# A change to a kernel

A Trainium2 kernel in Tile. Each change is traced through the code before it is run; then its result is given, and at the end why.

## The inputs

From the reference program:

~~~python
D_MODEL = 1024
BATCH = 1
SEQ = 256
DEPTH = 2
GRID_W = 64
MEM_LEN = 256
HEAD_DIM = 64
Q_BLOCK = 128
ROPE_THETA = 10000.0
LN_EPS = 1e-5
RMS_EPS = 1e-6
NA_HEADS = 4
NA_ROWS = 8
NA_COLS = 16
GQA_HEADS = 8
GQA_KV_HEADS = 2
GQA_GROUP = GQA_HEADS // GQA_KV_HEADS
MLA_HEADS = 4
MLA_Q_RANK = 256
MLA_KV_RANK = 128
MLA_NOPE = 64
MLA_ROPE = 32
MLA_V = 64
N_BRANCH = 3
A_WIDTH = NA_HEADS * HEAD_DIM
B_WIDTH = GQA_HEADS * HEAD_DIM
C_WIDTH = MLA_HEADS * MLA_V
IN_SPLITS = (A_WIDTH, A_WIDTH, A_WIDTH,
             B_WIDTH, GQA_KV_HEADS * HEAD_DIM, GQA_KV_HEADS * HEAD_DIM,
             MLA_Q_RANK, MLA_KV_RANK, MLA_ROPE,
             N_BRANCH * D_MODEL)
IN_COLS = sum(IN_SPLITS)
MEM_HEADS = 4
MEM_HEAD_DIM = D_MODEL // MEM_HEADS
D_FF = ((8 * D_MODEL // 3 + 127) // 128) * 128
N_EXPERTS = 8
TOP_K = 2
N_DENSE = (DEPTH + 1) // 2
N_MOE = DEPTH // 2
ALPHA = (2 * DEPTH) ** 0.25
BETA = (8 * DEPTH) ** -0.25
ATT_HEADS = D_MODEL // HEAD_DIM
MAX_REACH = 2048
def setup_inputs(seed=0):
    out = dict(first_inputs(seed))
    for name, value in second_inputs(seed + 1).items():
        if name != "x":
            out[name + "_2"] = value
    return out
def setup_inputs(seed=0):
    import zlib
    import numpy as np
    out = dict(_drawn_inputs(seed))
    spreads = {}
    factors = {'na_rpb': 2.83,
     'gqa_q_norm': 8.0,
     'gqa_k_norm': 8.0,
     'mla_q_norm': 4.377,
     'mla_kv_norm': 3.814,
     'ssm_a_re_2': 200.0,
     'ssm_glu_b_2': 8.0,
     'ssm_a_im_2': 30.76,
     'ssm_log_dt_2': 34.648,
     'ssm_b_re_2': 42.792,
     'ssm_b_im_2': 42.856,
     'ssm_c_re_2': 43.44,
     'ssm_c_im_2': 42.568}
    for name, (base, spread) in spreads.items():
        noise = np.random.default_rng([zlib.crc32(name.encode()), seed]).standard_normal(out[name].shape)
        drawn = base * np.exp(spread * noise) if base else spread * noise
        out[name] = jnp.asarray(drawn.astype(out[name].dtype))
    for name, factor in factors.items():
        out[name] = (out[name] * factor).astype(out[name].dtype)
    return out
~~~

## The kernel

This version passes the check below. Parts that the changes do not touch are left out, as marked.

~~~python
import math
from contextlib import ExitStack, contextmanager, nullcontext
import numpy as np
import concourse.bass as bass
import concourse.tile as tile
from concourse import mybir
from concourse.bass import ds, ts
F32 = mybir.dt.float32
F32R = mybir.dt.float32r
I32 = mybir.dt.int32
BF16 = mybir.dt.bfloat16
AF = mybir.ActivationFunctionType
# ... lines 13 to 15 left out
P = 128
T = 256
D = 1024
DEPTH = 2
ALPHA = (2 * DEPTH) ** 0.25
LN_EPS = 1e-5
RMS_EPS = 1e-6
D_FF = 2816
NE = 8
NEG = -1e30
RAW, WHL, LNF = 6, 4, 2
QB = "naqk"
MSHARE, ESHARE = 0, 3
OSHARE = 0
PGA = False
PSIL = False
ESTEP = (2, 2, 2, 1, 6)
OPOOL = (1, 4)
SPARE = 4
BRO = (0, 2, 1)
# ... lines 36 to 41 stand in the diff
XR, RR = 4, 2
ER, EX, EL, EY = 3, 1, 5, 24
EARLY = ([(0, i) for i in range(4, 9)] + [(ER, i) for i in range(5)] + [(EL, 0), (EL, 1)],
# ... lines 45 to 50 stand in the diff
    return nc.vector
HT = 128
C_LNG, C_LNB = 0, 56
C_MQ, C_MKV = 112, 116
C_PRE = 118
C_PSC = 134
C_D, C_GB = 150, 154
C_N = 158
class Cat:
    def __init__(self, *xs):
        self.at = [(x, k) for x in xs for k in range(x[0].shape[1])]
    def __getitem__(self, i):
        return _CatPart(self, i)
class _CatPart:
    def __init__(self, cat, i):
        self.cat, self.i = cat, i
    def __getitem__(self, key):
        x, k = self.cat.at[key[1]]
        return x[self.i][(key[0], k) + tuple(key[2:])]
class Net:
    def __init__(self, ctx, tc, I):
        self.tc, self.nc, self.I = tc, tc.nc, I
        nc = self.nc
        E = ctx.enter_context
# ... lines 75 to 80 left out
        self.sm = E(tc.tile_pool(name="sm", bufs=2))
# ... lines 82 to 84 left out
        self.turn = self.share = self.spare = 0
        self.after = None
        self.step = None
        self.ring, self.ringat = None, -1
        self.cst = {}
        for n in ("ident", "pp"):
# ... lines 91 to 94 left out
        self.pp = self.cst["pp"]
    @contextmanager
    def phase(self, name):
        with self.tc.tile_pool(name=name, bufs=1, reuse_waits="tile") as p:
# ... lines 99 to 101 left out
    def mmps(self, name="ps", tag="ps"):
        return self.pm.tile([P, 512], F32, tag=tag, name=name, bufs={"ps": 3, "sc": 2, "pv": 1}[tag])
    def tps(self, name="tp"):
        return self.pt.tile([P, 512], F32, tag="tp", name=name)
    def bcast(self, row, n, tag, bufs=1):
        t = self.keep.tile([P, n], F32, tag=tag, name=tag, bufs=bufs)
        self.rowload(t, row)
        return t
    def rsqrt(self, out, var, n, eps, scale=1.0):
        v = self.nc.vector
        ve = self.sm.tile([P, n], F32, tag="rs_v", name="rs_v", bufs=3)
        t = self.sm.tile([P, n], F32, tag="rs_t", name="rs_t", bufs=3)
        v.tensor_scalar(ve, var, scale, eps, op0=ALU.mult, op1=ALU.add)
# ... lines 115 to 136 left out
    def wtile(self, src, name="w"):
# ... lines 138 to 145 left out
        after = None
        if self.spare or self.share and self.turn % self.share == 0:
            sub, after = nc.gpsimd, self.after if self.spare else None
            self.spare = max(0, self.spare - 1)
        queue = self.tc.issue_after(after.ins) if after else nullcontext()
        H = self.wh.tile([P, kb, n], F32R, tag="wh", name=f"{name}_h")
        L = self.wl.tile([P, kb, n], F32R, tag="wl", name=f"{name}_l")
        if isinstance(raw, list):
            parts = [(raw[a], a, a + 1) for a in range(kb)]
        else:
            step = max(1, 1024 // n)
            parts = [(raw[:, a:min(kb, a + step)], a, min(kb, a + step)) for a in range(0, kb, step)]
        for r, a, b in parts:
            nc.scalar.copy(H[:, a:b], r)
            with queue:
                sub.tensor_tensor(L[:, a:b], r, H[:, a:b].bitcast(F32), op=ALU.subtract)
        return H, L
    def split(self, src, H, L, scale=None):
        nc = self.nc
        if scale is None:
            ins = nc.scalar.copy(H, src)
            nc.vector.tensor_tensor(L, src, H.bitcast(F32), op=ALU.subtract)
        else:
            ins = nc.scalar.activation(H, src, AF.Copy, scale=scale)
            nc.vector.scalar_tensor_tensor(L, src, scale, H.bitcast(F32), op0=ALU.mult, op1=ALU.subtract)
        return ins
    def mm3(self, ps, sH, sL, mH, mL, first, last, skip=False):
        mm = self.nc.tensor.matmul
        mm(ps, sH, mH, start=first, stop=False, skip_group_check=skip)
        mm(ps, sL, mH, start=False, stop=False, skip_group_check=skip)
        mm(ps, sH, mL, start=False, stop=last, skip_group_check=skip)
    def xT(self, kb, tag, bufs=1):
# ... lines 178 to 180 left out
        H = pool.tile([P, kb, T], F32R, tag=tag + "h", name=tag + "h", bufs=bufs)
        L = pool.tile([P, kb, T], F32R, tag=tag + "l", name=tag + "l", bufs=bufs)
        return H, L
    def lin_tok(self, x, w, c0, n, evac, name="w", tag="ps", lag=False):
        xH, xL = x[0], x[1]
        kb = w.shape[0] // P
        steps = list(range(0, kb, 2))
        ps = [self.mmps(tag=tag) for _ in range(2)]
        tail = steps[-WHL:] if lag else []
        late = []
        def go(h, a, H, L):
            for k in range(a, min(kb, a + 2)):
                self.mm3(ps[h][:, :n], xH[:, k, ts(h, P)], xL[:, k, ts(h, P)], H[:, k - a], L[:, k - a],
                         k == 0, k == kb - 1)
        for a in steps:
            H, L = self.wtile(w[a * P:min(kb, a + 2) * P, c0:c0 + n], name)
            go(0, a, H, L)
            if a in tail:
                late.append((1, a, H, L))
            else:
                go(1, a, H, L)
        if lag:
            evac(0, ps[0][:, :n])
        for q in late:
            go(*q)
        for h in range(1 if lag else 0, 2):
            evac(h, ps[h][:, :n])
    def lin_tok_pair(self, x, w, evac):
        for c in range(2):
            self.lin_tok(x, w, 512 * c, 512, evac(c), name="wpo", tag=("ps", "sc")[c], lag=(c == 1))
    def lin_feat(self, x, w, c0, n, evac, name="w", tag="ps"):
        for c in range(0, n, 2 * P):
            ps = self.mmps(tag=tag)
            self.feat_mm(x, w, c0 + c, [ps[:, ts(i, T)] for i in range(2)], name, bank=True)
            for i in range(2):
                evac(c // P + i, ps[:, ts(i, T)])
    def feat_mm(self, x, w, c0, outs, name="w", bank=False):
        n = len(outs) - 1
        kb = w.shape[0] // P
        for a in range(0, kb, 4):
            b = min(kb, a + 4)
            H, L = self.wtile(w[a * P:b * P, c0:c0 + P * len(outs)], name)
# ... lines 223 to 226 left out
    def transpose_to(self, src, x, k0, half, nblk, gcol=None, bcol=None, scale=None):
        nc = self.nc
        xH, xL = x
        for a in range(0, nblk, 4):
# ... lines 231 to 237 left out
            if gcol is None:
                self.split(src3, hh, ll, scale)
            elif bcol is None:
                for k in range(a, b):
                    self.evacuated = self.split(src3[:, k - a], hh[:, k - a], ll[:, k - a], gcol[:, k:k + 1])
            else:
                f = self.sm.tile([P, 4, P], F32, tag="lnf", name="lnf", bufs=LNF)
                for k in range(a, b):
                    g, o = gcol[:, k:k + 1], bcol[:, k:k + 1]
                    if k - a < 3:
                        self.evacuated = nc.scalar.activation(f[:, k - a], src3[:, k - a], AF.Identity, scale=g,
# ... lines 249 to 252 left out
                nc.vector.tensor_tensor(ll, f[:, :b - a], hh.bitcast(F32), op=ALU.subtract)
# ... lines 254 to 256 left out
    def ln_stats(self, r, st=None):
        v = self.nc.vector
        mv = self.sm.tile([P, 2], F32, tag="ln_mv", name="ln_mv")
        rs = self.sm.tile([P, 1], F32, tag="ln_rs", name="ln_rs")
        nb = self.sm.tile([P, 1], F32, tag="ln_nb", name="ln_nb")
        if st is None:
            st = self.sm.tile([P, 2, 6], F32, tag="ln_st", name="ln_st")
# ... lines 264 to 268 left out
    def ln_scale(self, r, rs, nb):
        self.nc.scalar.activation(r[:, :512], r[:, :512], AF.Identity, scale=rs, bias=nb)
        self.nc.vector.tensor_scalar(r[:, 512:], r[:, 512:], rs, nb, op0=ALU.mult, op1=ALU.add)
    def layer_norm(self, r, idx, half, x):
        _, rs, nb = self.ln_stats(r)
        self.ln_scale(r, rs, nb)
        self.transpose_to(r, x, 0, half, 8, self.pp[:, C_LNG + 8 * idx:], self.pp[:, C_LNB + 8 * idx:])
# ... lines 276 to 284 left out
    def rowload(self, t, row):
        src = bass.AP(tensor=row.tensor, offset=row.offset, ap=[[0, P], [1, t.shape[-1]]])
        self.nc.sync.dma_start(t, src)
    def rtile(self):
        return self.keep.tile([P, D], F32, tag="rt", name="rt", bufs=2)
    def new_h(self):
        return [self.keep.tile([P, D], F32, tag=f"h{t}", name=f"h{t}", bufs=1) for t in range(2)]
# ... lines 292 to 301 left out
    def residual_sum(self, x, w, mid=None):
# ... lines 303 to 308 left out
        for c in range(2):
            self.lin_tok(x, w, c * 512, 512, evac(c), name="wres", lag=(c == 1))
# ... lines 311 to 321 left out
        ps = self.mmps("sc", "sc")
# ... lines 323 to 327 left out
    def att_probs(self, ps, scale, bias=None, pr=None):
# ... lines 329 to 331 left out
        mx = self.sm.tile([P, 2], F32, tag="mx", name="mx", bufs=4)
        ng = self.sm.tile([P, 2], F32, tag="ng", name="ng", bufs=4)
        sm = self.sm.tile([P, 2], F32, tag="sm", name="sm", bufs=4)
        src = ps.rearrange("p (i k) -> p i k", k=T)
        if bias is not None:
            for i in range(2):
                v.tensor_tensor_reduce(pr[:, i], src[:, i], bias[:, i], scale, -3e38, op0=ALU.add, op1=ALU.max,
                                       accum_out=mx[:, i:i + 1])
            src, scale = pr, 1.0
        else:
            v.tensor_reduce(mx, src, axis=AX.X, op=ALU.max)
        v.tensor_scalar(ng, mx, -scale, None, op0=ALU.mult)
        for i in range(2):
            nc.scalar.activation(pr[:, i], src[:, i], AF.Exp, scale=scale, bias=ng[:, i:i + 1],
                                 accum_out=sm[:, i:i + 1])
        v.reciprocal(sm, sm)
        for i in range(2):
            NRM(nc).tensor_scalar(pr[:, i], pr[:, i], sm[:, i:i + 1], None, op0=ALU.mult)
        return pr
    def att_pT(self, pr, causal=False):
# ... lines 352 to 357 left out
        if causal:
            nc.scalar.copy(pT[:, 0], tp[:, :T])
            nc.scalar.copy(pT[:, 1, P:], tp[:, T + P:])
        else:
            nc.scalar.copy(pT, tp.rearrange("p (k q) -> p k q", q=T))
        return pT
    def att_pv(self, vs, pTs, causal=False):
        ps = self.mmps("pv", "pv")
# ... lines 366 to 374 left out
    def rope(self, dst, src, cos, sin, half, tmp):
# ... lines 376 to 380 left out
        t1, t2 = tmp[:, 0], tmp[:, 1]
        v.tensor_tensor(t1, a, s, op=ALU.mult)
        v.tensor_tensor(t2, b, s, op=ALU.mult)
        v.tensor_tensor(dst[:, :, :half], a, c, op=ALU.mult)
        v.tensor_tensor(dst[:, :, half:], b, c, op=ALU.mult)
        v.tensor_tensor(dst[:, :, :half], dst[:, :, :half], t2, op=ALU.subtract)
# ... lines 387 to 392 left out
    def hybrid(self, x, l):
        nc, v, act = self.nc, self.nc.vector, self.act
        I = self.I
# ... lines 396 to 401 left out
        gn = self.sm.tile([P, 2, 64], F32, tag="gqan", name="gqan", bufs=1)
        for i, n in enumerate(("gqa_q_norm", "gqa_k_norm")):
            row = I[n][l]
            nc.sync.dma_start(gn[:, i], bass.AP(tensor=row.tensor, offset=row.offset, ap=[[0, P], [1, 64]]))
        z = [act.tile([P, 1440], F32, tag=f"z{t}", name=f"z{t}") for t in range(2)]
        def ev(c0, n):
            def f(t, ps):
                if n > 256:
                    nc.scalar.copy(z[t][:, c0:c0 + n // 2], ps[:, :n // 2])
                    nc.vector.tensor_copy(z[t][:, c0 + n // 2:c0 + n], ps[:, n // 2:])
                else:
                    nc.scalar.copy(z[t][:, c0:c0 + n], ps)
            return f
        self.lin_tok(x, w, 1536, 416, ev(1024, 416), name="wc")
        cx = self.xT(3, "cx")
        for t in range(2):
            cz = z[t][:, 1024:1408]
            ss = self.sm.tile([P, 2], F32, tag="css", name="css")
            rr = self.sm.tile([P, 2], F32, tag="crr", name="crr")
            sq = act.tile([P, 256], F32, tag="scrA", name="csq")
            nc.scalar.activation(sq, cz[:, :256], AF.Square, scale=1.0 / 16, accum_out=ss[:, 0:1])
            nc.scalar.activation(sq[:, :128], cz[:, 256:], AF.Square, scale=128 ** -0.5, accum_out=ss[:, 1:2])
# ... lines 424 to 426 left out
            self.transpose_to(cz, cx, 0, t, 2, gcol=self.pp[:, C_MQ + 2 * l:])
            self.transpose_to(cz[:, 256:], cx, 2, t, 1, gcol=self.pp[:, C_MKV + l:])
        qkT = act.tile([P, 4, T], F32, tag="naqk", name="naqk")
        self.lin_feat(x, w, 0, 512, lambda b, ps: nc.scalar.mul(qkT[:, b], ps, 0.125 if b < 2 else 1.0), name="wna")
# ... lines 431 to 433 left out
        def ev_q(t, ps):
            nc.scalar.copy(qc[t], ps.rearrange("p (h d) -> p h d", d=96))
        def ev_kv(t, ps):
            p4 = ps.rearrange("p (h c d) -> p h c d", c=2, d=64)
            nc.scalar.copy(kc[t][:, :, :64], p4[:, :, 0])
            nc.vector.tensor_copy(vc[t], p4[:, :, 1])
        self.lin_tok((cx[0][:, :2], cx[1][:, :2]), I["mla_w_uq"][l], 0, 384, ev_q, name="wuq")
        self.lin_tok((cx[0][:, 2:], cx[1][:, 2:]), I["mla_w_ukv"][l], 0, 512, ev_kv, name="wukv")
        qcT = act.tile([96, 4, T], F32, tag="qcT", name="qcT")
        kcT = act.tile([96, 4, T], F32, tag="kcT", name="kcT")
        for t in range(2):
# ... lines 445 to 449 left out
            for src, dst in ((qc[t], qcT), (kc[t], kcT)):
# ... lines 451 to 453 left out
                nc.scalar.copy(dst[:, :, ts(t, P)], tp[:96].rearrange("p (b q) -> p b q", q=P))
        self.lin_tok(x, w, 512, 512, ev(0, 512), name="wb")
        self.lin_tok(x, w, 1024, 512, ev(512, 512), name="wb")
        yT = self.xT(8, "x")
        def attend(pairs, y0, scale, bias=None):
            def finish(b, hs, pTs):
                o = self.att_pv([vv for _, _, vv in hs], pTs)
                self.split(o, yT[0][:, y0 + b], yT[1][:, y0 + b])
            for b, hs in enumerate(pairs):
                pTs = []
                for i, (q, k, _) in enumerate(hs):
                    pr = None
                    if bias is not None:
                        pr = act.tile([P, 2, T], F32, tag="pr", name="nab", bufs=4)
                        nc.sync.dma_start(pr, bias[2 * b + i].rearrange("(t q) k -> q t k", q=P))
                    pTs.append(self.att_pT(self.att_probs(self.att_scores([q], [k]), scale, pr, pr)))
                finish(b, hs, pTs)
# ... lines 471 to 476 left out
        attend(na, 0, 1.0, I["nab"][l])
        qb = act.tile([P, 4, T], F32, tag=QB, name="qb")
        kb = act.tile([P, T], F32, tag="kb", name="kb")
        for t in range(2):
            qk = z[t][:, 256:896].rearrange("p (h d) -> p h d", d=64)
            sq = act.tile([P, 10, 64], F32, tag="scrA", name="gsq")
            ss = self.sm.tile([P, 10], F32, tag="gss", name="gss")
            rr = self.sm.tile([P, 10], F32, tag="grr", name="grr")
            nc.scalar.activation(sq, qk, AF.Square)
# ... lines 486 to 496 left out
            nc.scalar.copy(qb[:, :, ts(t, P)], tp.rearrange("p (b q) -> p b q", q=P))
            tp = self.tps()
            nc.tensor.transpose(tp[:, :P], qr[:, 8:10, :].rearrange("p h d -> p (h d)"), self.ident)
            nc.scalar.copy(kb[:, ts(t, P)], tp[:, :P])
# ... lines 501 to 503 left out
        attend([[gq(2 * b), gq(2 * b + 1)] for b in range(4)], 2, 0.125)
        ml = [[(qcT[:, 2 * b + i], kcT[:, 2 * b + i], [vc[t][:, 2 * b + i] for t in range(2)]) for i in range(2)]
              for b in range(2)]
        attend(ml, 6, 96 ** -0.5)
        gt, mg, mx = {}, [], []
        def gates(br, c):
            for t in range(2):
                gt[br, c, t] = act.tile([P, 512], F32, tag=f"gt{t}", name=f"gt{t}", bufs=3)
            self.lin_tok(x, w, 1952 + 1024 * br + 512 * c, 512,
                         lambda t, ps: nc.scalar.activation(gt[br, c, t], ps, AF.Tanh, scale=0.5), name="wg")
        def project(br, nm, k0, kn, c):
# ... lines 515 to 521 left out
            self.lin_tok((yT[0][:, k0:k0 + kn], yT[1][:, k0:k0 + kn]), I[nm][l], 512 * c, 512, ev_p, name="wp")
# ... lines 523 to 530 left out
        for br in BRO:
# ... lines 532 to 534 left out
            for c in range(2):
                project(br, nm, k0, kn, c)
                if br == BRO[2]:
                    for t in range(2):
                        self.transpose_to(mg[t][:, ts(c, 512)], mx, 4 * c, t, 4, scale=0.5)
                more(1)
        return mx
    def mem_x(self, tag):
        x = self.xT(8, tag)
        m = self.act.tile([P, 2, D], F32, tag="mraw", name="mraw")
        self.nc.sync.dma_start(m, self.I["mem"].rearrange("(t p) c -> p t c", p=P))
        for t in range(2):
            self.transpose_to(m[:, t], x, 0, t, 8)
        return x
    def memory_k(self, l, memx, part):
        if part == 0:
            self.kmT = self.kvp.tile([P, 8, T], F32, tag="kmT", name="kmT")
# ... lines 552 to 576 stand in the diff
                for kb in range(2):
                    nc.tensor.matmul(ps[:, ts(j, T)], self.vm[:, kb, h * 256 + j * P:h * 256 + j * P + P],
                                     pTs[h][:, kb], start=(kb == 0), stop=(kb == 1))
            self.split(ps.rearrange("p (j q) -> p j q", q=T), yT[0][:, 2 * h:2 * h + 2], yT[1][:, 2 * h:2 * h + 2])
        return yT
    def ffn(self, x, l):
        nc, act = self.nc, self.act
        w = self.I["ffn_w_gu"][0]
        hid = self.xT(22, "hid")
        for c in range(11):
            pss = [self.mmps("gu"), self.mmps("gu", "sc")]
            for i in range(2):
                self.feat_mm(x, w, D_FF * i + 256 * c, [ps[:, ts(i, T)] for ps in pss], "wgu")
            for j, ps in enumerate(pss):
                s = self.sm.tile([P, T], F32, tag="sil", name="sil", bufs=2)
                nc.scalar.activation(s, ps[:, :T], AF.Silu)
                nc.vector.tensor_tensor(s, s, ps[:, T:], op=ALU.mult)
                self.split(s, hid[0][:, 2 * c + j], hid[1][:, 2 * c + j])
        return self.residual(hid, self.I["ffn_w_down"][0], 3 + 3 * l)
    def moe_setup(self, idx):
# ... lines 597 to 607 left out
        for i, c in enumerate((C_LNG, C_LNB)):
            col = self.pp[:, c + 8 * idx:c + 8 * idx + 8].unsqueeze(2).to_broadcast([P, 8, NE])
            v.tensor_tensor(self.rgb[:, :, i], rr, col, op=ALU.mult)
        ps = self.mmps("rsum", "pv")
# ... lines 612 to 616 left out
    def prefetch(self, part):
        nc, act = self.nc, self.act
        if part == 0:
# ... lines 620 to 626 left out
            room += [[self.sm.tile([P, 512], F32, tag="lnf", name="early", bufs=LNF) for _ in range(2)]]
# ... lines 628 to 631 left out
        for (e, i), t in zip(EARLY[part], room):
            c0, a = at[i]
            src = self.I["moe_w_gu"][0, e][a * P:(a + 2) * P, c0:c0 + 512]
            if isinstance(t, list):
# ... lines 636 to 642 left out
    def logits(self, r, c):
# ... lines 644 to 648 left out
        for t in range(2):
# ... lines 650 to 655 left out
            nc.scalar.copy(f[:, a:a + 4], tp.rearrange("p (k q) -> p k q", q=P))
# ... lines 657 to 660 left out
    def route(self, r):
# ... lines 662 to 669 left out
        for t in range(2):
            rs, nb = self.stats[t]
            c = self.sm.tile([P, NE], F32, tag="rlc", name="rlc")
# ... lines 673 to 687 left out
        ps = self.mmps("pos", "pv")
# ... lines 689 to 700 left out
    def gates(self):
# ... lines 702 to 707 left out
        v.tensor_tensor(self.gate, lg, mx.unsqueeze(2).to_broadcast(sh), op=ALU.subtract)
# ... lines 709 to 713 left out
    def experts(self, acc, base, pairs):
# ... lines 715 to 721 left out
        for e0 in pairs:
# ... lines 723 to 728 left out
            for f in range(8):
# ... lines 730 to 736 left out
                for i in range(2):
                    self.split(ps[:, ts(i, P)], xg[i][0][:, f], xg[i][1][:, f])
            for i in range(2):
                self.expert(e0 + i, xg[i], pt[:, :, i], acc)
    def expert(self, e, xg, pt, acc):
# ... lines 742 to 751 left out
        nc.scalar.copy(ps_, tp[:, :256].rearrange("p (t s) -> p t s", s=P))
        gs = self.sm.tile([P, 1], F32, tag="gslot", name="gslot", bufs=2)
        v.tensor_copy(gs, tp[:, 256:257])
        hid = [act.tile([P, 22, P], F32R, tag=f"eh{q}", name=f"eh{q}") for q in "hl"]
        for c in range(6):
            n = min(512, D_FF - 512 * c)
            pa, pg = self.mmps("ea"), self.mmps("eg", "sc")
            for ps, c0 in ((pa, 512 * c), (pg, D_FF + 512 * c)):
                for a in range(0, 8, 2):
                    H, L = self.wtile(wgu[a * P:(a + 2) * P, c0:c0 + n], "we")
# ... lines 762 to 767 left out
            if self.step and e in SSMAT and c in SSMC:
                self.step(ins)
# ... lines 770 to 773 left out
            self.split(tp[:, :n].rearrange("p (k t) -> p k t", t=P), hid[0][:, 4 * c:4 * c + nb],
                       hid[1][:, 4 * c:4 * c + nb])
        py = [self.mmps("ey"), self.mmps("ey", "sc")]
        for c in range(2):
            for a in range(0, 22, 2):
                H, L = self.wtile(wd[a * P:(a + 2) * P, ts(c, 512)], "wd")
# ... lines 780 to 783 left out
            self.split(py[c], yh, yl, gs)
# ... lines 785 to 789 left out
    def moe(self, x, w, idx, between, after):
# ... lines 791 to 802 left out
        hs = [self.keep.tile([P, 2, D], F32R, tag="x" + q, name="hs" + q, bufs=2) for q in "hl"]
# ... lines 804 to 807 left out
        for t in range(2):
            for c in range(2):
                sl = ts(c, 512)
                h = self.h[t][:, sl]
                with self.tc.issue_after(self.anchor.ins):
# ... lines 813 to 815 left out
                    self.split(h, self.hs[0][t][:, sl], self.hs[1][t][:, sl])
        with self.tc.issue_after(self.anchor.ins):
            self.gates()
        for t in range(2):
            nc.scalar.activation(self.h[t], self.h[t], AF.Copy, scale=ALPHA)
# ... lines 821 to 827 left out
        self.spare, self.after = SPARE, ins
        steps = between()
        self.step = lambda ins: self.behind(ins, steps)
# ... lines 831 to 833 left out
        self.share, self.step, self.after, self.ring = 0, None, None, None
# ... lines 835 to 838 left out
        for w, c0, a in after[:RAW]:
            src = w[a * P:(a + 2) * P, c0:c0 + 512]
            ahead[src.tensor.name, src.offset] = self.fetch(src, "we")
        n = nc.values_load(self.cmax[0:1, 0:1], min_val=0, max_val=T)
        with self.tc.If(n > P):
            main = self.rawpool, self.rawat
            self.rawpool, self.rawat = self.keep, dict(tag="rt", bufs=2)
# ... lines 846 to 853 left out
    def moe_norm(self, idx, l):
        nc, v, act = self.nc, self.nc.vector, self.act
        g, b = (act.tile([P, D], F32, tag=f"xg{q}", name=f"xg{q}", bufs=3) for q in "hl")
# ... lines 857 to 859 left out
        for i, c in enumerate((C_LNG, C_LNB)):
            v.tensor_tensor(gp[:, i], self.pp[:, c + 8 * idx:c + 8 * idx + 8],
                            self.pp[:, C_PRE + 8 * l:C_PRE + 8 * l + 8], op=ALU.mult)
# ... lines 863 to 871 left out
    def rms_scale(self, tmp, after):
# ... lines 873 to 875 left out
        ss = self.sm.tile([P, 2], F32, tag="pn_s", name="pn_s")
        rs = act.tile([P, 2], F32, name="pn_r")
        for t in range(2):
            with self.tc.issue_after(after.ins):
                nc.scalar.activation(self.rtile(), self.h[t], AF.Square, accum_out=ss[:, t:t + 1])
        self.rsqrt(rs, ss, 2, RMS_EPS, 1.0 / D)
        ps = self.tps("row")
# ... lines 883 to 886 left out
        row = act.tile([P, T], F32, name="rrow")
        nc.scalar.copy(row, ps[:, :T])
        return rs, row
    def post_norm(self, x, w, l, out=None):
# ... lines 891 to 893 left out
        ss = [self.sm.tile([P, 2], F32, tag="po_s", name="po_s") for t in range(2)]
        def ev(c):
            def f(t, ps):
                j = self.sm.tile([P, 512], F32, tag="lnf", name="sqj", bufs=LNF)
                nc.scalar.activation(j, ps, AF.Square, accum_out=ss[t][:, c:c + 1])
# ... lines 899 to 902 left out
                rs = self.sm.tile([P, 1], F32, tag="po_r", name="po_r")
                self.rsqrt(rs, ss[t][:, 0:1], 1, RMS_EPS, 1.0 / D)
# ... lines 905 to 912 left out
    def pre_norm(self, l):
        x = self.xT(8, "x")
        for t in range(2):
            self.transpose_to(self.h[t], x, 0, t, 8, self.pp[:, C_PRE + 8 * l:])
# ... lines 917 to 922 left out
    def exp_parts(self, x, n, name):
# ... lines 924 to 929 left out
        v.tensor_scalar(k, xx, math.log2(math.e), m, op0=ALU.mult, op1=ALU.add)
# ... lines 931 to 933 left out
        self.horner(q, f, [1.0 / math.factorial(i) for i in range(8, 0, -1)])
# ... lines 935 to 940 left out
    def ssm_prepare(self):
        nc, v, act = self.nc, self.nc.vector, self.act
        I = self.I
# ... lines 944 to 947 left out
        def tt(o, a, b, op):
            v.tensor_tensor(o, a, b, op=op)
            return o
# ... lines 951 to 956 left out
        tt(xr, ar, dt, ALU.mult)
        tt(th, ai, dt, ALU.mult)
# ... lines 959 to 963 left out
        tt(em, q, s, ALU.mult)
        v.tensor_scalar(s, s, -1.0, None, op0=ALU.add)
        tt(em, em, s, ALU.add)
# ... lines 967 to 970 left out
        c3 = 2 * math.pi - c1 - c2
        k, tr = small("ss_k"), small("ss_tr")
        v.tensor_scalar(k, th, 1 / (2 * math.pi), m, op0=ALU.mult, op1=ALU.add)
# ... lines 974 to 978 left out
        v.tensor_scalar(ph, tr, 1 / (2 * math.pi), 3072.0, op0=ALU.mult, op1=ALU.add)
# ... lines 980 to 983 left out
        v.tensor_scalar(pl, pl, 1 / (2 * math.pi), None, op0=ALU.mult)
# ... lines 985 to 987 left out
        tt(h2, hf, hf, ALU.mult)
        F = math.factorial
# ... lines 990 to 997 left out
        tt(re, re, ct, ALU.add)
        tt(im, im, self.decay, ALU.mult)
        yield
        nr, kr, ki = small("ss_nr"), small("ss_kr"), small("ss_ki")
        tt(nr, ar, ar, ALU.mult)
        tt(t1, ai, ai, ALU.mult)
        tt(nr, nr, t1, ALU.add)
        v.reciprocal(nr, nr)
        tt(kr, re, ar, ALU.mult)
        tt(t1, im, ai, ALU.mult)
        tt(kr, kr, t1, ALU.add)
        tt(kr, kr, nr, ALU.mult)
        tt(ki, im, ar, ALU.mult)
        tt(t1, re, ai, ALU.mult)
        tt(ki, ki, t1, ALU.subtract)
        tt(ki, ki, nr, ALU.mult)
        self.cmat = rot.tile([P, 2, 16, 32], F32, tag="ssck", name="ssck")
        for p0 in range(0, 16, 8):
            yield
            q8 = slice(p0, p0 + 8)
            B = [P, 8, 32]
# ... lines 1019 to 1023 left out
            c0, c1 = self.cmat[:, 0, q8], self.cmat[:, 1, q8]
            tt(c0, cm[0], krb, ALU.mult)
            tt(t5, cm[1], kib, ALU.mult)
            tt(c0, c0, t5, ALU.subtract)
            tt(t5, cm[0], kib, ALU.mult)
            tt(c1, cm[1], krb, ALU.mult)
            v.scalar_tensor_tensor(c1, c1, -1.0, t5, op0=ALU.mult, op1=ALU.subtract)
        W = HT + 1
        iot = act.tile([P, W], F32, tag="ssio", name="ssio")
        nc.sync.dma_start(iot, I["iota256"][:, :W])
        self.rot = rot.tile([P, 2, 16, W], F32, tag="rot", name="rot")
        for q4 in range(0, 16, 2):
            yield
            B = [P, 2, W]
            it = iot.unsqueeze(1).to_broadcast(B)
# ... lines 1039 to 1055 stand in the diff
    def ssm(self, u):
        nc, v, act = self.nc, self.nc.vector, self.act
        mm, g = nc.tensor.matmul, SSE(nc)
        NH = T // HT
        B = [P, 2 * NH, HT]
        zs = []
        for po in range(4):
            del zs[:]
            for pq in range(4):
                p = 4 * po + pq
                rows = slice(32 * pq, 32 * pq + 32)
                ps = self.mmps("bu", "sc")
                for j in range(2):
                    mm(ps[:, ts(j, T)], self.bmat[rows, po, j], u[rows, po], start=True, stop=True,
# ... lines 1070 to 1079 left out
                g.tensor_tensor(m1[:, 1], m1[:, 1], m2[:, 0], op=ALU.subtract)
                r = self.decay[:, p:p + 1].to_broadcast([P, HT])
                init = [0.0, 0.0]
                for h in range(NH):
                    if h:
                        ini = self.sm.tile([P, 2], F32, tag="sini", name="sini")
# ... lines 1086 to 1092 left out
                    for j in range(2):
                        v.tensor_tensor_scan(z[:, j, ts(h, HT)], r, m1[:, j, ts(h, HT)], init[j],
                                             op0=ALU.mult, op1=ALU.add)
                v.tensor_tensor(q1, qz, c, op=ALU.mult)
                g.tensor_tensor(q2, qz, s, op=ALU.mult)
                g.tensor_tensor(m1[:, 0], m1[:, 0], m2[:, 1], op=ALU.subtract)
                g.tensor_tensor(m1[:, 1], m1[:, 1], m2[:, 0], op=ALU.add)
                zs.append(m1)
                if pq < 3:
                    yield
            ps = self.mmps("sy", "pv")
            for j in range(2):
# ... lines 1105 to 1112 stand in the diff
        (self.nc.gpsimd if PSIL else self.nc.vector).tensor_tensor(dst, ps, row, op=ALU.mult)
        self.nc.scalar.activation(s, dst, AF.Tanh, scale=0.5)
        self.nc.vector.scalar_tensor_tensor(dst, s, 1.0, dst, op0=ALU.add, op1=ALU.mult)
    def causal_probs(self, pr, q, k, scale, bias):
        nc, v = self.nc, self.nc.vector
        ps = self.mmps("sc", "sc")
        nc.tensor.matmul(ps[:, :P], q[:, :P], k[:, :P], start=True, stop=True)
        nc.tensor.matmul(ps[:, P:3 * P], q[:, P:], k, start=True, stop=True)
        mx, ng, sm = (self.sm.tile([P, 2], F32, tag=n, name=n, bufs=4) for n in ("mx", "ng", "sm"))
        cols = [slice(0, P), slice(P, 3 * P)]
        parts = [pr[:, c] for c in cols]
        for i, c in enumerate(cols):
            v.tensor_tensor_reduce(pr[:, c], ps[:, c], bias[:, c], scale, -3e38, op0=ALU.add, op1=ALU.max,
                                   accum_out=mx[:, i:i + 1])
        v.tensor_scalar(ng, mx, -1.0, None, op0=ALU.mult)
        for i, a in enumerate(parts):
            nc.scalar.activation(a, a, AF.Exp, bias=ng[:, i:i + 1], accum_out=sm[:, i:i + 1])
        v.reciprocal(sm, sm)
        for i, a in enumerate(parts):
            nc.scalar.activation(a, a, AF.Copy, scale=sm[:, i:i + 1])
        return pr
    def causal_pT(self, pr):
# ... lines 1135 to 1138 left out
        self.nc.scalar.copy(pT, tp[:, :3 * P])
        return pT
    def causal_pv(self, vs, pTs):
        ps = self.mmps("pv", "pv")
# ... lines 1143 to 1147 left out
        return ps[:, :T]
    def even(self, x):
        nc, v, act = self.nc, self.nc.vector, self.act
        I = self.I
        w = I["even_w_in_2"][0]
        self.epool = act
        rs, row = self.rms_scale(("pT", 4), self.evacuated)
        re = self.load_tok("rope_e", pool=act)
        bias = act.tile([P, 3 * P], F32, name="dil_bias")
        nc.sync.dma_start(bias, I["dil_bias"])
        y = act.tile([P, 4, T], F32, tag="su", name="su")
        qkT = [act.tile([P, 8, T], F32, tag=n, name=n) for n in ("eqT", "ekT")]
# ... lines 1160 to 1166 stand in the diff
            z = [self.rtile(), self.rtile()]
            for c in range(2):
                self.lin_tok(x, w, D * i + 512 * c, 512, scaled(lambda t: z[t][:, ts(c, 512)]), name="weq")
                between[c]()
            for t in range(2):
                h3 = z[t].rearrange("p (h d) -> p h d", d=64)
                tmp = act.tile([P, 2, 16, 8], F32, tag="etmp", name="etmp")
                self.rope(h3[:, :, :16], h3[:, :, :16], re[:, t, :8], re[:, t, 8:], 8, tmp)
                for a in range(0, 8, 4):
                    tp = self.tps()
                    for b in range(4):
                        nc.tensor.transpose(tp[:, ts(b, P)], z[t][:, ts(a + b, P)], self.ident)
                    nc.scalar.copy(qkT[i][:, a:a + 4, ts(t, P)], tp.rearrange("p (b q) -> p b q", q=P))
        def gate(b, ps):
            ga[b] = act.tile([P, T], F32, tag="ega", name="ega", bufs=2)
            self.silu2(ga[b], ps, row)
        def attend(b):
            pr = self.rtile()
            pTs = [self.causal_pT(self.causal_probs(pr[:, 512 * i:512 * i + 3 * P],
                                                    *(a[64 * i:64 * i + 64, b] for a in qkT), 0.125, bias))
                   for i in range(2)]
            if b % 2 == 0:
                self.lin_feat(x, w, 3072 + P * b, 256, lambda i, ps: gate(b + i, ps), name="wega")
            o = self.causal_pv([[vv[:, t, 64 * (2 * b + i):64 * (2 * b + i) + 64] for t in range(2)]
                                for i in range(2)], pTs)
            m = self.sm.tile([P, T], F32, tag="sil", name="sil", bufs=2)
            (nc.gpsimd if PGA else v).tensor_tensor(m, o, ga[b], op=ALU.mult)
            self.split(m, mx[0][:, b], mx[1][:, b], 0.5)
        self.share, self.spare = ESHARE, 4
        with self.phase("ssm"):
            self.bmat = self.act.tile([P, 4, 2, P], F32, tag="ssb", name="ssb")
            nc.sync.dma_start(self.bmat, I["ssm_b"])
            pairs = self.ssm(y)
            def step(n):
                for _ in range(n):
                    next(pairs, None)
            def state():
                self.lin_feat(x, w, 4096, 512, lambda b, ps: v.tensor_tensor(y[:, b], ps, row, op=ALU.mult), name="weu")
            qk(0, [state, lambda: step(ESTEP[0])])
            qk(1, [lambda: step(ESTEP[0])] * 2)
# ... lines 1207 to 1229 stand in the diff
                s = self.sm.tile([P, T], F32, tag="sil", name="sil", bufs=2)
                nc.scalar.activation(s, ps, AF.Tanh, scale=0.5, bias=hb[:, b:b + 1])
                v.scalar_tensor_tensor(s, s, 1.0, y[:, b], op0=ALU.add, op1=ALU.mult)
                v.tensor_tensor(s, s, gs[:, b], op=ALU.mult)
                self.split(s, smx[0][:, b], smx[1][:, b], 0.125)
            for b in range(ESTEP[4], 8):
                attend(b)
            self.lin_feat(gx, I["ssm_glu_w_2"][0], 0, 512, glu, name="wglu")
            self.share = 0
            self.post_norm(Cat(mx, smx), I["even_w_out_2"][0], 0)
    def odd(self, x, out):
        nc, v, act = self.nc, self.nc.vector, self.act
        I = self.I
# ... lines 1243 to 1245 left out
        self.spare, self.share = SP[3], OSHARE
        rs, row = self.rms_scale(("pn", 5), self.evacuated)
# ... lines 1248 to 1250 left out
        def pool(b, ps):
# ... lines 1252 to 1255 left out
            v.tensor_tensor(u[:, Z:], ps, row, op=ALU.mult)
# ... lines 1257 to 1262 left out
            m = self.sm.tile([P, T], F32, tag="sil", name="pmx", bufs=2)
            v.scalar_tensor_tensor(m, cur[:, Z:], 1.0 / win, u[:, Z:], op0=ALU.mult, op1=ALU.subtract)
            v.tensor_tensor(m[:, :win], cur[:, Z:Z + win], inv[:, g, :win], op=ALU.mult)
            v.tensor_tensor(m[:, :win], m[:, :win], u[:, Z:Z + win], op=ALU.subtract)
            self.split(m, mixed[0][:, b], mixed[1][:, b])
        self.lin_feat(x, w, 0, 2048, pool, name="wou")
        gs = act.tile([P, 16, T], F32, tag="ogs", name="ogs")
        self.lin_feat(x, w, 2048, 2048, lambda b, ps: self.silu2(gs[:, b], ps, row), name="wog")
        yx = self.xT(16, "oy")
        for g in range(4):
            def ev(b, ps, g=g):
                b = 4 * g + b
                s = self.sm.tile([P, T], F32, tag="sil", name="sil", bufs=2)
                v.scalar_tensor_tensor(s, ps, self.pp[:, C_PSC + b:C_PSC + b + 1], gs[:, b],
                                       op0=ALU.mult, op1=ALU.mult)
                self.split(s, yx[0][:, b], yx[1][:, b], 0.5)
            self.lin_feat((mixed[0][:, 4 * g:4 * g + 4], mixed[1][:, 4 * g:4 * g + 4]), I["pool_w_2"][0, g], 0, 512,
                          ev, name="wpl")
        self.post_norm(yx, I["odd_w_out_2"][0], 1, out)
    def run(self, out):
        I = self.I
        with self.phase("kv") as self.kvp:
# ... lines 1285 to 1292 stand in the diff
                with self.phase(f"mem{l}"):
                    memx = self.mem_x("mem")
                    self.spare = SPW
                    x = self.residual(x, I["w_out"][l], 1 + 3 * l)
                    self.spare = 0
                    with self.phase("matt"):
# ... lines 1299 to 1314 stand in the diff
                self.moe(x, I["mem_wo"][1], 5, self.ssm_prepare, [(w, c, a) for c in (0, 512) for a in range(0, 8, 2)])
                x = self.moe_norm(6, 0)
            with self.phase("even"):
                self.even(x)
        with self.phase("odd"):
            self.odd(self.pre_norm(1), out)
def tile_kernel(tc, I, out):
    with ExitStack() as ctx:
        Net(ctx, tc, I).run(out)
def layout(inputs):
    f = np.float32
    a = {n: np.ascontiguousarray(v) for n, v in inputs.items()}
    I = {n: a[n] for n in (
        "w_in", "gqa_q_norm", "gqa_k_norm", "mla_w_uq", "mla_w_ukv", "w_proj_a", "w_proj_b", "w_proj_c", "w_out",
        "mem_wq", "mem_wkv", "mem_wo", "ffn_w_gu", "ffn_w_down", "moe_router", "moe_w_gu", "moe_w_down",
# ... lines 1330 to 1336 left out
    lng = np.concatenate([a["emb_ln_g"][None], a["ln_g"].reshape(6, D)])
    lnb = np.concatenate([a["emb_ln_b"][None], a["ln_b"].reshape(6, D)])
    I["lng"], I["lnb"] = lng, lnb
    I["pp"] = np.ascontiguousarray(np.concatenate([cols(v) for v in (
# ... lines 1341 to 1343 left out
    c0 = np.clip(c - 8, 0, 48)
    ok = (c[None, :] >= c0[:, None]) & (c[None, :] < c0[:, None] + 16)
# ... lines 1346 to 1373 left out
    mult = (dl <= 128).astype(int) + (dl % 4 == 0) + (dl % 16 == 0)
    mult = np.where(dl >= 0, mult, 0)
# ... lines 1376 to 1378 left out
    I["inv_count"] = np.broadcast_to(
        np.stack([1.0 / np.minimum(tt_ + 1, w) for w in (2, 4, 8, 16)]).astype(f), (P, 4, 16)).copy()
# ... lines 1381 to 1385 left out
    I["tri"] = np.broadcast_to(tri.reshape(-1), (P, 2 * NE * NE)).copy()
    I["iota128"] = np.broadcast_to(np.arange(P, dtype=f), (P, P)).copy()
    I["iota256"] = np.broadcast_to(np.arange(T, dtype=f), (P, T)).copy()
    return {n: np.ascontiguousarray(v) for n, v in I.items()}
def kernel(**inputs):
    import concourse.bacc as _bacc
    from concourse.bass_utils import run_bass_kernel_spmd as _run
    inputs = {n: np.asarray(v) for n, v in inputs.items()}
    nc = _bacc.Bacc("TRN2", target_bir_lowering=False, num_devices=1)
    arrays, I = {}, {}
    for n, v in layout(inputs).items():
        arrays[f"in_{n}_dram"] = v
        I[n] = nc.dram_tensor(f"in_{n}_dram", v.shape, mybir.dt.from_np(v.dtype), kind="ExternalInput").ap()
    out = nc.dram_tensor("out_0_dram", (1, T, D), F32, kind="ExternalOutput").ap()
# ... lines 1400 to 1403 left out
~~~

## The check

Each version is built for the chip and then run in the instruction-level simulator with its race detector on. The run must end, and the outputs must be finite and agree with the reference within bounds. A version can fail by a data race, a semaphore race, a deadlock, NaN or inf, wrong values, a read of memory that it has not written, or a refusal by the build. The simulator fills memory that was never written with NaN and refuses most reads of bytes that still belong to an earlier tile. Tile gives a tile its slot at its first write; tiles of one tag take their slots in the order in which the code first writes them, while other ready work may be reordered; a deadlock over slots is found when the kernel is built. The race detector takes semaphore waits and drains, with what follows from them, as order. Queue order serves between TensorE's matmuls and transposes, except in the row-tile case below; on another engine it does not order a compute instruction's write after an earlier compute instruction's read, whatever the distance. It also counts as data races, when nothing orders them, two engines on one PSUM bank and 32-partition quadrant, reads included; two matmuls from different row tiles of one tiling mode into one bank and quadrant; and two Pool instructions in which different Q7 cores both read or both write the same 16 partitions, the cores being counted from each operand's start partition. A wait on an engine's compute instruction covers its earlier compute instructions. Most reads of SBUF or PSUM bytes last written under another tensor's name are refused, padding included.

## Change 1, to the kernel above

~~~diff
--- before.py
+++ after.py
@@ -36,6 +36,11 @@
 SPW = 4
 ADDP = (1,)
 PQ1 = False
+V0, V1, V2, V3 = (0, 512), (512, 512), (512, 256), (768, 256)
+START = (0, 1, 2, 3)
+FILL = (((V0, V2), (V3,)), ((V0, V2), (V3,)), ((0, 1), (2, 3)))
+GXW = 1
+GSAT = (4, 5)
 SP = (4, 4, 4, 6)
 SSMAT = (1, 2, 3, 4, 5, 6, 7)
 SSMC = (1, 4)
@@ -45,6 +50,8 @@
          [(EX, 16), (EX, 17), (0, EY)])
 def AFF(nc):
     return nc.gpsimd
+def ROTE(nc):
+    return nc.vector
 def SSE(nc):
     return nc.gpsimd
 def NRM(nc):
@@ -552,25 +559,31 @@
         k = self.kmT
         self.lin_feat(memx, self.I["mem_wkv"][l], 256 * part, 256,
                       lambda b, ps: self.nc.scalar.copy(k[:, 2 * part + b], ps), name="wmk")
-    def memory_v(self, l, memx, c):
-        if c == 0:
+    def memory_v(self, l, memx, c0, n):
+        if c0 == 0:
             self.vm = self.kvp.tile([P, 2, D], F32, tag="vm", name="vm")
         vm = self.vm
-        self.lin_tok(memx, self.I["mem_wkv"][l], D + 512 * c, 512,
-                     lambda t, ps: self.nc.scalar.copy(vm[:, t, ts(c, 512)], ps), name="wmv")
+        self.lin_tok(memx, self.I["mem_wkv"][l], D + c0, n,
+                     lambda t, ps: self.nc.scalar.copy(vm[:, t, c0:c0 + n], ps), name="wmv")
+    def fill(self, memx, l, items, spare=0):
+        self.spare = spare
+        for i in items:
+            if isinstance(i, tuple):
+                self.memory_v(l, memx, *i)
+            else:
+                self.memory_k(l, memx, i)
+        self.spare = 0
     def memory_attention(self, x, l, memx):
         nc, act = self.nc, self.act
         I = self.I
-        self.spare = SP[0]
-        self.memory_v(l, memx, 0)
-        self.spare = 0
+        self.fill(memx, l, FILL[l][0], SP[0])
         qT = act.tile([P, 8, T], F32, tag="qmT", name="qmT")
         self.lin_feat(x, I["mem_wq"][l], 0, D, lambda b, ps: nc.scalar.copy(qT[:, b], ps), name="wmq")
         yT = self.xT(8, "x")
         pTs = [self.att_pT(self.att_probs(self.att_scores([qT[:, 2 * h + j] for j in range(2)],
                                                           [self.kmT[:, 2 * h + j] for j in range(2)]), 1.0 / 16))
                for h in range(4)]
-        self.memory_v(l, memx, 1)
+        self.fill(memx, l, FILL[l][1])
         for h in range(4):
             ps = self.mmps("pv", "pv")
             for j in range(2):
@@ -1039,17 +1052,19 @@
             phb, plb = (a[:, q4:q4 + 2].unsqueeze(2).to_broadcast(B) for a in (ph, pl))
             f = act.tile(B, F32, tag="ssc0", name="ssf")
             g = act.tile(B, F32, tag="ssc1", name="ssg")
-            tt(f, it, phb, ALU.mult)
-            v.tensor_scalar(g, f, m, -m, op0=ALU.add, op1=ALU.add)
-            tt(f, f, g, ALU.subtract)
-            tt(g, it, plb, ALU.mult)
-            tt(f, f, g, ALU.add)
+            rv = ROTE(nc)
+            rt = lambda o, a, b, op: rv.tensor_tensor(o, a, b, op=op)
+            rt(f, it, phb, ALU.mult)
+            rv.tensor_scalar(g, f, m, -m, op0=ALU.add, op1=ALU.add)
+            rt(f, f, g, ALU.subtract)
+            rt(g, it, plb, ALU.mult)
+            rt(f, f, g, ALU.add)
             for j, off in ((1, 0.0), (0, 0.25)):
                 if off:
-                    v.tensor_scalar(f, f, off, None, op0=ALU.add)
-                v.tensor_scalar(g, f, m, -m, op0=ALU.add, op1=ALU.add)
-                tt(g, f, g, ALU.subtract)
-                v.tensor_scalar(g, g, 0.4999999, -0.4999999, op0=ALU.min, op1=ALU.max)
+                    rv.tensor_scalar(f, f, off, None, op0=ALU.add)
+                rv.tensor_scalar(g, f, m, -m, op0=ALU.add, op1=ALU.add)
+                rt(g, f, g, ALU.subtract)
+                rv.tensor_scalar(g, g, 0.4999999, -0.4999999, op0=ALU.min, op1=ALU.max)
                 nc.scalar.activation(self.rot[:, j, q4:q4 + 2], g, AF.Sin, scale=2 * math.pi)
         self.nsin = rot.tile([P, 16], F32, name="nsin")
         v.tensor_scalar(self.nsin, self.rot[:, 1, :, HT], -1.0, None, op0=ALU.mult)
@@ -1105,8 +1120,14 @@
                 for pq in range(4):
                     mm(ps[32 * pq:32 * pq + 32, :T], self.cmat[:, j, 4 * po + pq], zs[pq][:, j],
                        start=(j == 0), stop=(j == 1), skip_group_check=True, tile_position=(0, 32 * pq))
-            v.scalar_tensor_tensor(u[:, po], u[:, po], self.pp[:, C_D + po:C_D + po + 1], ps[:, :T],
-                                   op0=ALU.mult, op1=ALU.add)
+            y = u[:, po]
+            v.scalar_tensor_tensor(y, y, self.pp[:, C_D + po:C_D + po + 1], ps[:, :T], op0=ALU.mult, op1=ALU.add)
+            t2 = self.sm.tile([P, T], F32, tag="sil", name="sg", bufs=2)
+            nc.scalar.activation(t2, y, AF.Square)
+            v.tensor_scalar(t2, t2, 0.044715, 1.0, op0=ALU.mult, op1=ALU.add)
+            v.tensor_tensor(t2, t2, y, op=ALU.mult)
+            nc.scalar.activation(t2, t2, AF.Tanh, scale=math.sqrt(2 / math.pi))
+            v.scalar_tensor_tensor(y, t2, 1.0, y, op0=ALU.add, op1=ALU.mult)
             yield
     def silu2(self, dst, ps, row):
         s = self.sm.tile([P, T], F32, tag="sil", name="sil", bufs=2)
@@ -1160,7 +1181,7 @@
         vv = act.tile([P, 2, D], F32, tag="ev", name="ev")
         gs = act.tile([P, 4, T], F32, tag="egs", name="egs")
         mx = self.xT(8, "x")
-        ga, done = {}, []
+        ga = {}
         def scaled(dst):
             return lambda t, ps: nc.scalar.activation(dst(t), ps, AF.Copy, scale=rs[:, t:t + 1])
         def qk(i, between):
@@ -1207,23 +1228,25 @@
             for c in range(2):
                 self.lin_tok(x, w, 2 * D + 512 * c, 512, scaled(lambda t: vv[:, t, ts(c, 512)]), name="wev")
                 step(ESTEP[1])
-            self.lin_feat(x, w, 4608, 512, lambda b, ps: self.silu2(gs[:, b], ps, row), name="wegs")
+            def gate_s(i):
+                self.lin_feat(x, w, 4608 + 256 * i, 256, lambda b, ps: self.silu2(gs[:, 2 * i + b], ps, row),
+                              name="wegs")
+            for i in range(2):
+                if GSAT[i] < 0:
+                    gate_s(i)
             step(ESTEP[2])
-            for b in range(8):
-                if b < ESTEP[4]:
-                    attend(b)
-                    step(ESTEP[3])
+            for b in range(ESTEP[4]):
+                attend(b)
+                for i in range(2):
+                    if GSAT[i] == b:
+                        gate_s(i)
+                step(ESTEP[3])
             step(16)
         with self.phase("glu"):
             smx = self.xT(4, "smx")
-            t2 = self.act.tile([P, 4, T], F32, tag="sg", name="sg")
-            nc.scalar.activation(t2, y, AF.Square)
-            v.tensor_scalar(t2, t2, 0.044715, 1.0, op0=ALU.mult, op1=ALU.add)
-            v.tensor_tensor(t2, t2, y, op=ALU.mult)
-            nc.scalar.activation(t2, t2, AF.Tanh, scale=math.sqrt(2 / math.pi))
-            v.scalar_tensor_tensor(y, t2, 1.0, y, op0=ALU.add, op1=ALU.mult)
             gx = self.xT(4, "sgx")
-            self.split(y, gx[0], gx[1], 0.5)
+            for b in range(0, 4, GXW):
+                self.split(y[:, b:b + GXW], gx[0][:, b:b + GXW], gx[1][:, b:b + GXW], 0.5)
             hb = self.sm.tile([P, 4], F32, tag="ghb", name="ghb", bufs=1)
             v.tensor_scalar(hb, self.pp[:, C_GB:C_GB + 4], 0.5, None, op0=ALU.mult)
             def glu(b, ps):
@@ -1285,8 +1308,7 @@
             with self.phase("start"):
                 memx = self.mem_x("x")
                 x = self.embed()
-                for i in range(4):
-                    self.memory_k(0, memx, i)
+                self.fill(memx, 0, START)
             for l in range(DEPTH):
                 with self.phase(f"hyb{l}"):
                     x = self.hybrid(x, l)
@@ -1299,16 +1321,10 @@
                         x = self.memory_attention(x, l, memx)
                     if l == 0:
                         x = self.residual(x, I["mem_wo"][l], 2)
-                        self.spare = SP[1]
-                        for i in range(2):
-                            self.memory_k(1, memx, i)
-                        self.spare = 0
+                        self.fill(memx, 1, FILL[2][0], SP[1])
                         with self.phase("ffn"):
                             x = self.ffn(x, l)
-                        self.spare = SP[2]
-                        for i in range(2, 4):
-                            self.memory_k(1, memx, i)
-                        self.spare = 0
+                        self.fill(memx, 1, FILL[2][1], SP[2])
         with self.phase("rot") as self.rotp:
             with self.phase("moe"):
                 w = I["even_w_in_2"][0]
~~~

### Trace

1. The hunks in order.
   - Constants: `V0..V3`, `START`, `FILL`, `GXW = 1`, `GSAT = (4, 5)`.
   - `ROTE` returns `nc.vector`.
   - `memory_v` takes `(c0, n)` and writes `vm[:, t, c0:c0 + n]` (PSUM tag `ps`). `fill` dispatches tuples to `memory_v`, integers to `memory_k`, and sets `self.spare`.
   - `memory_attention` calls `fill` twice.
   - `ssm_prepare` sends the rotation arithmetic through `rv`/`rt`, on tiles `ssc0` and `ssc1`.
   - `ssm` gains a GELU per `po`, in `t2`, `sm` pool, tag `sil`, bufs 2.
   - `even` drops `done`, moves the `wegs` projection into `gate_s(i)` among the `attend` calls, removes tile `sg`, and splits `y` into `gx` one block at a time.
   - `run` replaces loops of `memory_k` by `fill`.

2. The `FILL` indices. For l = 0, `FILL[0][0]` is `(V0, V2)` and `FILL[0][1]` is `(V3,)`, a one-element tuple, so the loop yields `(768, 256)` and not the integers 768 and 256. `FILL[1]` is the same. `FILL[2][0]` is `(0, 1)`, integers, reaching `memory_k(1, ...)`; `FILL[2][1]` gives parts 2 and 3. `START` gives parts 0 to 3 at layer 0. Does any column of `vm` stay unwritten? V0 writes 0:512, V2 writes 512:768, V3 writes 768:1024. The last read is h = 3, j = 1: columns 896:1024, inside V3. Each half t is written, because `evac` runs for h = 0 and 1. All 1024 columns have a writer under the one tile, since `c0 == 0` occurs once per layer and comes first.

3. Source columns. The weight slice starts at `D + c0`: 1024, 1536, 1792, with widths 512, 256, 256, ending at 2048. The old code covered 1024 to 2048 too. In `lin_tok` with n = 256, the matmul writes `ps[h][:, :256]` and `evac` reads the same 256 columns. `wtile` makes `[P, 2, 256]`; `step` is 1024 // 256 = 4, so there is one part, (0, 2). The 256 columns lie in one PSUM bank of 512 fp32, and the k = 0 matmul carries `start`. Nothing reads beyond what this call wrote.

4. `spare`. In the first `fill` it is 4: V0 has steps a = 0, 2, 4, 6, so four `wtile` calls use it up and V2 runs with 0. `self.after` is None in this stage, so `issue_after` is not entered. The subtraction on Pool reads `r` and `H` in SBUF and writes `L` in SBUF, which is legal; no PSUM operand is involved. After `fill` the value is 0, as it was after the old code's explicit reset. The second `fill` in `matt` sets 0 where 0 already stood. For `START` the initial value is 0 as well.

5. Could the reused `vm` slot block at layer 1? V0 at l = 1 is the first write of a new `vm` in a one-slot tag. The old `vm` was last read by layer 0's `pv` matmuls, which come earlier in the code and need nothing from layer 1. The release therefore arrives.

6. Rotation block. `rt` is `rv.tensor_tensor(o, a, b, op=op)` with `rv = nc.vector`, the same engine, operands and order as `tt`. The offset loop still goes j = 1 with 0.0, then j = 0 with 0.25. Instruction for instruction the block is unchanged.

7. GELU inside `ssm`. Question: does it change `u` before a reader that needs the old value? For po = 0 the matmuls read `u[rows, 0]` for pq = 0 to 3, all emitted before `y = u[:, 0]` is updated. For po = 1 they read `u[rows, 1]`, a different block; po = 3 likewise only block 3. The state projection writes all four blocks before the first `step`, since `between[0]` is `state`. No later reader wants the pre-GELU value: `glu` multiplies by `y[:, b]` after GELU in both versions, and `gx` splits after GELU.

8. The arithmetic. Square(y), times 0.044715 plus 1, times y, Tanh with scale sqrt(2/pi), then (t2 + 1) * y. This matches the removed lines, and the 0.5 remains in the split. The scalar/vector alternation on `t2` and `y` is a read-after-write chain across engines; Tile tracks each access and emits the waits. The in-place forms read and write identical ranges, so the VectorE warning on partially overlapping operands does not apply.

9. PSUM `sy` in tag `pv`, one slot: its only reader is still the `scalar_tensor_tensor` with one PSUM tensor input, as the Trainium skill's PSUM page allows at most one. The following five instructions touch only SBUF.

10. Can tag `sil`, two slots, deadlock? `t2` is allocated and last used with no `yield` between. The other `sil` tiles there (`silu2`'s s, `attend`'s m, `glu`'s s) are also finished before the next allocation. In the order b = 4: m is split, then `gate_s(0)` makes two s tiles, then a step may make `t2`. No tile's completion needs a later `sil` tile. All are `[P, T]`, so the tag does not grow.

11. Does the generator finish? Yields per po are 3 + 1 = 4, so 16 in all. Steps: 2 in `qk(0)`, 4 in `qk(1)`, 4 in the `wev` loop, 2, then 6 in the attend loop, making 18, plus `step(16)`. The po = 3 GELU is emitted before its sixteenth yield, inside phase `ssm`, before `glu` reads `y`.

12. `gs`. `GSAT[0] = 4` and `GSAT[1] = 5` are both below `ESTEP[4] = 6`, so both run. `gate_s(0)` takes columns 4608:4864 into gs blocks 0 and 1; `gate_s(1)` takes 4864:5120 into 2 and 3. `lin_feat` with n = 256 makes one trip with c // P + i = 0, 1. The lambda is called inside the call, so `i` is not stale. Outside `silu2`, the first reads are in `glu`, after both. The `ega` pair: at b = 4 `ga[4]` and `ga[5]` are created; `gate_s(0)` falls between their uses but takes no `ega` slot, so `ga[5]` survives for attend(5).

13. `done` has no reader in the whole printed body of `even`. Removing `sg` frees 4 KiB in phase `glu`. The new split runs b = 0, 1, 2, 3 with slices `b:b+1`, shapes `[P, 1, T]` on all operands; four trips cover `gx` fully before `lin_feat` consumes it.

14. Weighing. The riskiest new access is the in-place GELU on `u[:, po]` interleaved with later steps; step 7 closes it, as every matmul of a block precedes its update and other blocks are disjoint. Slot order in `sil`, column coverage of `vm` and both `gs` halves close too. The code left out around `wtile` and the pool choice in `xT` meets no new kind of call. The forecast is that the version passes.

Verdict before the run: it passes the check (chance of passing: 92 in 100).

### Result

The version passed the check.

## Why change 1 passed

A near version read memory that it had not written, or went out of bounds:

~~~text
RuntimeError: Attempt to read data for sbuf tensor egs_24474 (id: 4816) accessed memory that's potentially conflicting with
  - ehl_15428 (line 759, 
~~~

From that version to this one (the hunks that bear on the fault; 5 others are left out):

~~~diff
--- before.py
+++ after.py
@@ -30,5 +30,5 @@
 PGA = False
 PSIL = False
-ESTEP = (2, 2, 2, 1, 5)
+ESTEP = (2, 2, 2, 1, 6)
 OPOOL = (1, 4)
 SPARE = 4
~~~

The place most easily broken was `gs` (tag `egs`). `glu` reads `gs[:, b]` for b = 0 to 3, but each half is now written only when the attend loop reaches its trigger: `if GSAT[i] == b`, inside `for b in range(ESTEP[4])`. The sole other call needs `GSAT[i] < 0`.

With `GSAT = (4, 5)` and `ESTEP = (2, 2, 2, 1, 6)`, b runs 0 to 5. `gate_s(0)` at b = 4 writes blocks 0 and 1, and `gate_s(1)` at b = 5 writes blocks 2 and 3, all before phase `glu`.

The near version had 5 as the last entry. Its loop ended at b = 4 and `gate_s(1)` was never called. The remaining attends, `for b in range(ESTEP[4], 8)`, hold no `gate_s` call. Blocks 2 and 3 kept the bytes of an earlier expert tile. The message names `egs_24474` as read and `ehl_15428`, the `f"eh{q}"` tile, as the old owner. The reader is likely `v.tensor_tensor(s, s, gs[:, b], op=ALU.mult)` at b = 2; the message names no instruction. The rule, that most reads of bytes last written under another tensor's name are refused, comes from the checker and the message; the missing write comes from the code. The near version on a chip: not run.

The trace in hindsight. Step 12 decided it: it tested both `GSAT` entries against `ESTEP[4] = 6` and matched each call to its two blocks.

Step 10 has one false point. After b = 4, "then a step may make `t2`" is wrong. The nexts before the loop are 2 + 4 + 4 + 2 = 12, so the sixteenth, which makes the last `t2`, comes at b = 3; b = 4 makes the seventeenth and gets nothing. The deadlock conclusion stands.

Recounted and correct: 16 yields, 18 steps before `step(16)`, 4 KiB for `sg`, `vm` columns 0 to 1023.

Step 3's "there is one part" rests on the left-out fetch lines in `wtile`, where `raw` may be a list. The pass settles the `sil` and `vm` slot doubts under the builder and simulator.

To carry over. When a projection is moved under a trigger such as `GSAT[i] == b`, check every trigger value against the loop's actual bound, and check that every block of the tile read later has been written by then.
